# A change to a kernel

A Trainium2 kernel in Tile. Each change is traced through the code before it is run; then its result is given, and at the end why.

## The inputs

From the reference program:

~~~python
D_MODEL = 1024
BATCH = 1
SEQ = 2048
DEPTH = 1
D_INNER = D_MODEL
HEAD_DIM = 64
N_HEADS = D_INNER // HEAD_DIM
N_MIXERS = 2
GRID_W = 64
NA_ROWS = 8
NA_COLS = 16
NA_QBLOCK = 16
NA_KBLOCK = NA_QBLOCK + NA_COLS
DIL_PAIRS = ((128, 1), (512, 4), (2048, 16))
N_DIL_GROUPS = len(DIL_PAIRS)
RMS_EPS = 1e-6
NEG_INF = -1e30
kernel_name = "hybrid_natten_dilated_encoder"
_drawn_inputs = setup_inputs
def setup_inputs(seed: int = 0) -> dict:
    key = jax.random.key(seed)
    ks = jax.random.split(key, 10)
    f32 = jnp.float32
    n_in_a = 4 * D_INNER
    n_in_b = (3 * N_DIL_GROUPS + 1) * D_INNER
    return {
        "x": jax.random.normal(ks[0], (BATCH, SEQ, D_MODEL), f32),
        "norm_0": 1.0 + 0.02 * jax.random.normal(ks[1], (D_MODEL,), f32),
        "w_in_0": jax.random.normal(ks[2], (D_MODEL, n_in_a), f32) * D_MODEL ** -0.5,
        "rpb_0": 0.02 * jax.random.normal(ks[3], (N_HEADS, 2 * NA_ROWS - 1, 2 * NA_COLS - 1), f32),
        "w_out_0": jax.random.normal(ks[4], (D_INNER, D_MODEL), f32) * D_INNER ** -0.5,
        "norm_1": 1.0 + 0.02 * jax.random.normal(ks[5], (D_MODEL,), f32),
        "w_in_1": jax.random.normal(ks[6], (D_MODEL, n_in_b), f32) * D_MODEL ** -0.5,
        "w_out_1": jax.random.normal(ks[7], (D_INNER, D_MODEL), f32) * D_INNER ** -0.5,
        "norm_f": 1.0 + 0.02 * jax.random.normal(ks[8], (D_MODEL,), f32),
    }
def setup_inputs(seed=0):
    import zlib
    import numpy as np
    out = dict(_drawn_inputs(seed))
    spreads = {}
    factors = {'norm_0': 8.0, 'rpb_0': 24.106, 'norm_f': 8.985}
    for name, (base, spread) in spreads.items():
        noise = np.random.default_rng([zlib.crc32(name.encode()), seed]).standard_normal(out[name].shape)
        drawn = base * np.exp(spread * noise) if base else spread * noise
        out[name] = __import__('jax').numpy.asarray(drawn.astype(out[name].dtype))
    for name, factor in factors.items():
        out[name] = (out[name] * factor).astype(out[name].dtype)
    return out
~~~

## The kernel

This version passes the check below. Parts that the changes do not touch are left out, as marked.

~~~python
from contextlib import ExitStack
from types import SimpleNamespace
import numpy as np
import concourse.bass as bass
import concourse.tile as tile
from concourse import mybir
from concourse._compat import with_exitstack
from concourse.masks import make_identity
F32 = mybir.dt.float32
F32R = mybir.dt.float32r
BF16 = mybir.dt.bfloat16
I32 = mybir.dt.int32
# ... lines 13 to 16 left out
S, D, H, HD = 2048, 1024, 16, 64
ROWS, GW, KH, KW = 32, 64, 8, 16
NK = D // 128
NU = 4 * D // 256
NP = H // 2
EPS = 1e-6
ROOT = (0.703952253, 2.38924456)
ROOT_K = 2 * (2 * ROOT[0]) ** 2
NF_SCALE = -2 * ROOT[0] * 0.375 * ROOT_K ** 2
# ... lines 26 to 33 stand in the diff
TABLE_AT = {"mid": 0, "top": 1012, "end": 1748}
KINDS = {"q": 0, "k": 4, "v": 8, "g": 12}
def bias_tables(rpb):
    out = []
    for q0, k0, n in TABLES.values():
# ... lines 39 to 45 stand in the diff
                ok = (kr >= rs) & (kr < rs + KH) & (kc >= cs) & (kc < cs + KW)
                b = rpb[:, np.clip(kr - qr + KH - 1, 0, 2 * KH - 2), np.clip(kc - qc + KW - 1, 0, 2 * KW - 2)]
                got.append(np.where(ok, b, np.float32(NEG)).reshape(NP, 2, 32, -1))
            out.append(np.concatenate(got, axis=2).transpose(0, 2, 1, 3).reshape(NP, 128, -1))
    return np.concatenate(out, axis=2)
@with_exitstack
def build(ctx, tc, x, xr, xt, wg, bias, w_out, n0, nf, out):
    nc = tc.nc
    ctx.enter_context(tc.manual_schedule())
    dram = ctx.enter_context(tc.tile_pool(name="dram", bufs=1, space=DRAM))
    qd = [dram.tile([128, S], F32, name=f"qd{p}") for p in range(NP)]
    kd = [dram.tile([128, S], F32, name=f"kd{p}") for p in range(NP)]
    sgd = [dram.tile([128, S], F32, name=f"sgd{p}") for p in range(NP)]
    vd = [dram.tile([4, S, 128], F32, name=f"vd{u}") for u in range(2)]
    ogd = [dram.tile([128, 4, NP, 128], F32, name=f"ogd{T}") for T in range(4)]
# ... lines 61 to 64 left out
    def pool(name, bufs):
        p = ctx.enter_context(tc.tile_pool(name=name, bufs=bufs))
        return lambda shape, dt, nm: p.tile(shape, dt, name=nm, tag=name)
    one = ctx.enter_context(tc.tile_pool(name="one", bufs=1))
# ... lines 69 to 75 stand in the diff
    def vh(shape, dt, nm):
        if not vhalf:
# ... lines 78 to 83 stand in the diff
    pt = pool("pt", 1)
    mp = pool("mp", 10)
    ep = pool("ep", 2)
# ... lines 87 to 91 left out
    rbp = pool("rbp", 3)
    tiny = ctx.enter_context(tc.tile_pool(name="tiny", bufs=6))
# ... lines 94 to 99 left out
    for _ in range(8):
# ... lines 101 to 109 left out
    g0 = one.tile([128, NK], F32, name="g0")
    accs = [one.tile([128, 512], F32, name=f"acc{i}") for i in range(2)]
    nc.scalar.dma_start(g0, n0)
# ... lines 113 to 122 left out
    woh, wol = {}, {}
    quarters = {"B11": (0, 0), "B12": (0, 1), "B21": (1, 0), "B22": (1, 1)}
    def load_item(it):
        kind, a, b = it
# ... lines 127 to 135 left out
        kind, a, b = it
# ... lines 137 to 161 left out
    rows = {}
    def square(t, half, tile_):
        c = t // 4
        if c not in rows:
            rows[c] = tiny.tile([128, 8], F32, name="ss")
# ... lines 167 to 209 left out
    units_two = [(k, j) for j in range(3) for k in "kqg"]
# ... lines 211 to 217 left out
    end = len(halves)
# ... lines 219 to 234 left out
        kind, a, b = it
# ... lines 236 to 252 left out
        for _ in range(n):
# ... lines 254 to 264 left out
        while it in items[state["used"]:]:
# ... lines 266 to 273 left out
    def store(key, lag, f):
        n = len(later)
        while n and later[n - 1][0] > clock[0] + lag:
            n -= 1
        later.insert(n, (clock[0] + lag, key, f))
# ... lines 279 to 283 left out
    def must(*keys):
        assert all(k in written for k in keys), keys
        for n in range(len(later) - 1, -1, -1):
            if later[n][1] in keys:
                for _ in range(n + 1):
                    later.pop(0)[2]()
                break
# ... lines 291 to 294 left out
    def give(kind, hp, c, t, bank_=False):
        while sum(e[1][0] in "kqg" for e in later) > 1:
# ... lines 297 to 299 left out
        to, at = (lambda o: lay(kind, o), of(kind, t)) if bank_ else (lambda o: o, t)
# ... lines 301 to 340 left out
    def seven_products(us, c0, X1, also):
# ... lines 342 to 344 left out
        made, held = [0], []
# ... lines 346 to 373 left out
        def keep(n, home=None):
            kind = us[n][0]
            U[n, 1] = home or ep([128, 512], F32, "p1")
            nc.scalar.activation(lay(kind, U[n, 1]), of(kind, B[n, 1]), AF.Copy)
# ... lines 378 to 393 left out
        def scale_held():
# ... lines 395 to 397 left out
            held = None
# ... lines 399 to 488 left out
    def load_s(q, *js):
        for j in js:
            if q in vsp:
# ... lines 492 to 494 left out
                for i, t in enumerate(W[q, b]):
# ... lines 496 to 499 left out
    def split_s(q, *js):
        for j in js:
# ... lines 502 to 505 left out
            split_to(h, l, VR.pop((q, j)).rearrange("p (k c) -> p k c", c=256), None)
    def part_of_values(p, X, P, i):
        o = slice(i * 128, i * 128 + 128)
        for k in range(4):
            x, w = X[uses[P][1]][k], [a[:, k % 2] for a in W[w_of[P][k // 2]]]
            for m, (a, b) in enumerate(((x[0], w[0]), (x[0], w[1]), (x[1], w[0]))):
# ... lines 512 to 514 left out
    def stage_one():
        us = [("k", j) for j in range(4)] + [(k, j) for j in range(4) for k in "qg"]
        X1 = {f: [(xs([128, 512], F32R, "h"), xs([128, 512], F32R, "l")) for _ in range(4)]
              for f in ("B11", "B21", "B22")}
# ... lines 519 to 525 stand in the diff
                 "T4": [(mp, 512)] * 2 + [(qp, 512)] * 2 + [(vh, 512)] * 4}
        def load(f, *ks):
            for k in ks:
                load_x(0, f, k, land[f][k])
        def split(f, t, ks, scale=None):
            for k in ks:
                if f[0] == "T":
                    X1.setdefault(f, []).append(tuple(place_of(a) for a in slots[f][2 * k:2 * k + 2]))
                split_to(*X1[f][k], land[t][k], gain(scale, k) if isinstance(scale, str) else scale)
# ... lines 535 to 540 left out
        def square_rows(c, hs):
            for h in hs:
                t, j = 4 * c + h // 2, h % 2
                square(t, j, rows_in.pop((t, j)))
# ... lines 545 to 551 stand in the diff
                o = 512 * (b + h)
                nc.sync.dma_start(VS[f], wg[KINDS["v"] + 2 * u + a, :, o:o + 512])
        def value_sum(j, f):
# ... lines 555 to 558 left out
            if f in vsd:
                store(("vs", f, j), 3, lambda: nc.sync.dma_start(vsd[f][j], s))
        def value_split(j, f):
            h, l = ev([128, 512], F32R, "vsh"), ev([128, 512], F32R, "vsl")
            split_to(h, l, VS[f], None)
            for i, s in enumerate((h, l)):
                store(("vs", f, j, i), 5, lambda i=i, s=s: nc.sync.dma_start(vsp[f][j, i], s.bitcast(F32)))
        def ask_rows(m):
            more_rows[m] = xp([128, 512], F32, "row"), xp([128, 512], F32, "row")
            for j in range(2):
                nc.sync.dma_start(more_rows[m][j], xr[(8 + m) * 128:(9 + m) * 128, 512 * j:512 * j + 512])
        def square_more(m):
            for j, t in enumerate(more_rows.pop(m)):
# ... lines 572 to 577 left out
        seven = seven_products(us, 0, X1, None)[2]
        made = [0]
        def forms(to):
            while made[0] <= min(to, len(seq) - 1):
                seven.form(*seq[made[0]])
                made[0] += 1
        todo = {}
        def on(i, f, *a):
            todo.setdefault(i, []).append((f, a))
        then = []
        def step(i):
            n, P = seq[i]
            seven.product(n, P)
            now, then[:] = then[:], []
# ... lines 592 to 598 stand in the diff
                f(*a)
        def first_values(k, ts=(0, 1, 2, 3)):
            x = X1["B%d1" % (k // 4 + 1)][k % 4]
            h, l = W[0, k // 2][0][:, k % 2], W[0, k // 2][1][:, k % 2]
            for m, (a, b) in enumerate(((x[0], h), (x[0], l), (x[1], h))):
# ... lines 604 to 609 left out
        def sums(*ks):
            for k in ks:
                a, b, c = land["x11"][k], land["x12"][k], land["x22"][k]
                nc.scalar.activation(b, b, AF.Copy, scale=gain("x12", k))
# ... lines 614 to 616 left out
        def sums4(*ks):
            for k in ks:
                d = land["x21"][k]
                nc.vector.scalar_tensor_tensor(d, d, gain("x21", k), land["x11"][k], op0=OP.mult, op1=OP.subtract)
        def first_out(n):
            kind, j = us[n]
            evac(kind, 2 * j, 0, seven.B[n, 2], then)
        parts_ = slice(0, 256), slice(256, 512)
        load_v0(0, 0, 0, cols=parts_[0], by=nc.scalar)
        load_x(0, "x11", 0, land["x11"][0], parts_[0])
        nc.scalar.activation(tiny.tile([128, 8], F32, name="t")[:, :1], ones[:, :1], AF.Sqrt)
        load_v0(0, 1, 0, cols=parts_[0])
        load_x(0, "x11", 0, land["x11"][0], parts_[1])
# ... lines 630 to 636 left out
        for n in range(2):
            seven.load(n, "A11", qp)
# ... lines 639 to 748 left out
        on(16, seven.sum, 1, "S4")
# ... lines 750 to 752 left out
        on(23, seven.scale_held)
        def ask_pair(a):
            spot = mkp([128, 3, 512], F32, "raw")
            for i, f in enumerate(("A21", "A22", "A11")):
                seven.load(a, f, lambda *_: spot[:, i])
        for a in (2, 4):
# ... lines 759 to 761 left out
            for f in ("A21", "A22", "A11"):
                on(d[1], seven.load, b, f)
            for i, n in ((2, a), (3, b)):
                on(d[i], seven.load, n, "A12")
            for i, n, f in ((4, a, "S1"), (4, a, "S2"), (5, b, "S1"), (5, b, "S2"), (6, a, "S3"), (7, b, "S3"), (8, a, "S4"), (9, b, "S4")):
                on(d[i], seven.sum, n, f)
        for n in range(E, len(us)):
            b = C + 7 * (n - E)
            d = (-9, -6 if n == E else -7, -7, -6, -5, -3)
            for f in ("A21", "A22", "A11"):
                on(b + d[0], seven.load, n, f)
            on(b + d[1], seven.load, n, "A12")
            for i, f in zip(d[2:], ("S1", "S2", "S3", "S4")):
                on(b + i, seven.sum, n, f)
# ... lines 776 to 788 left out
            for d, f in ((7, "S3"), (8, "S2")):
                on(C + 9 * j + d, value_split, j, f)
# ... lines 791 to 797 stand in the diff
                spot2 = mkp([128, 3, 512], F32, "spot")
                L2[f] = [spot2[:, k] for k in range(3)] + [lp([128, 512], F32, "land")]
            else:
                L2[f] = [(xp if f == "x21" else vh)([128, 512], F32, "land") for _ in range(4)]
# ... lines 802 to 806 left out
        def split2(f, x, *ks):
            for k in ks:
                X2.setdefault(f, []).append((xs([128, 512], F32R, "h"), xs([128, 512], F32R, "l")))
# ... lines 810 to 823 left out
        def give_v(u, t, p, add):
# ... lines 825 to 829 left out
            store(("v", u, t), 8, lambda: nc.sync.dma_start(dst, v.rearrange("p (h d) -> p h d", h=4)))
        def late_value(P, i):
# ... lines 832 to 837 left out
            if P in (6, 7):
                U = U2 if P == 6 else U3
                U[i] = (ev if P == 6 else xp)([128, 512], F32, "u%d" % P)
                nc.vector.tensor_tensor(U[i], p, U1[i], OP.add)
            else:
                give_v(int(P != 3), i if P == 4 else 4 + i, p, {5: U3, 4: U1, 3: U2}[P][i])
        plan = {
# ... lines 845 to 860 left out
            (3, 0): [(split_v, 0, 0, 0), (split_v, 0, 1, 0), (load_next, "x12"), (load_v0, 0, 0, 2), (load_v0, 0, 1, 2)],
# ... lines 862 to 865 left out
        for P in (6, 7, 5, 4, 3):
# ... lines 867 to 873 left out
    def stage_two():
        x12, x11, x21 = L2["x12"], L2["x11"], L2["x21"]
        x22 = [xp([128, 512], F32, "land") for _ in range(4)]
# ... lines 877 to 879 left out
        slots = {"T2": [(mp, 512)] * 8,
                 "T3": [(sp, 512)] * 2 + sixth[:5] + [(qp, 512)],
                 "T4": [(vh, 512)] * 4 + [(mp, 512)] * 2 + [sixth[5], (lp, 512)]}
        OW = {}
        def out_rows(k):
            def g():
                if k % 2:
# ... lines 887 to 894 stand in the diff
            return g
        def out_sum(k, f):
# ... lines 897 to 901 left out
        def out_split(k, f):
            def g():
# ... lines 904 to 906 left out
                for i, s in enumerate((h, l)):
                    store(("ow", f, k, i), 5, lambda i=i, s=s: nc.sync.dma_start(wod[f][:, k, i], s.bitcast(F32)))
            return g
        def o(k, *fs):
            return [(out_sum if f[0] == "+" else out_split)(k, "T" + f[-1]) for f in fs]
        sums_at = {}
        for k in range(4):
            n = 2 * k - 8
            for i, f in enumerate([out_rows(k), None, *o(k, "+1", "=1", "+3", "=3", "+2", "=2", "+4", "=4")]):
                if f:
                    sums_at[n + i // 7, i % 7] = f
        def also(n, i):
            if (n, i) in sums_at:
                sums_at[n, i]()
            if n == 0:
# ... lines 922 to 936 stand in the diff
            nc.vector.scalar_tensor_tensor(to, ps, 0.5, u, op0=OP.mult, op1=OP.add)
        def give_v(u, t, ps, add):
            v = ev([128, 512], F32, "v")
            half(v, ps, add)
            dst = vd[u].rearrange("h n d -> n h d")[t * 128:t * 128 + 128]
# ... lines 942 to 947 stand in the diff
                    B[Q, i] = B[P, i]
# ... lines 949 to 955 stand in the diff
            elif P == 6:
                U2[i] = ev([128, 512], F32, "u2")
                half(U2[i], ps, U1[i])
            elif P == 7:
                U3[i] = xp([128, 512], F32, "u3")
                half(U3[i], ps, U1[i])
            elif P == 5:
                give_v(1, 12 + i, ps, U3[i])
            elif P == 4:
                give_v(1, 8 + i, ps, U1[i])
# ... lines 966 to 971 left out
        def sum3(*ks):
            for k in ks:
                T3[k] = xs([128, 512], F32, "t3")
                nc.vector.tensor_tensor(T3[k], x22[k], x12[k], OP.subtract)
# ... lines 976 to 979 left out
        def sum1(*ks):
            for k in ks:
                nc.vector.tensor_tensor(x12[k], x12[k], x11[k], OP.subtract)
# ... lines 983 to 985 left out
        def form(f, x, *ks):
            for k in ks:
# ... lines 988 to 991 left out
                X2.setdefault(f, []).append((h, l))
                split_to(h, l, x[k], None)
        all4 = (0, 1, 2, 3)
        plan = {
            (1, 0): [(split_v, 0, 0, 2), (split_v, 0, 1, 2)],
            (1, 1): [(split_v, 0, 0, 3), (split_v, 0, 1, 3), (norm, "x12", x12, *all4)],
# ... lines 998 to 1007 left out
            (7, 0): [(form, "T1", x12, 0, 1)],
            (7, 1): [(split_s, "S1", 0, 1)],
            (7, 2): [(split_s, "S1", 2, 3), (form, "T1", x12, 2, 3)],
# ... lines 1011 to 1024 left out
        for P in (1, 2, 6, 7, 5, 4, 3):
# ... lines 1026 to 1036 left out
    def projections():
        for n, (kind, j, ph, c) in enumerate(halves):
            state["half"] = n
            w = (KINDS[kind] + j, ph)
            for a in range(2):
                if n == len(halves) - 5 and a == 0:
                    for k in range(RES_EARLY):
# ... lines 1044 to 1053 stand in the diff
                give(kind, 2 * j + a, c, p, True)
# ... lines 1055 to 1075 stand in the diff
        def queries():
            QT[p, T] = qp([128, 512], F32, "q")
# ... lines 1078 to 1134 stand in the diff
            for s in range(2):
                places[half, s] = both[s][:, 256 * half:256 * half + WIDE * n]
            for h in range(4):
# ... lines 1138 to 1154 stand in the diff
            for s in range(2):
                o = 2 * half + s
                nc.scalar.activation(xs_[s], xs_[s], AF.Exp, bias=st[:, o:o + 1], scale=-1.0,
                                     accum_out=st[:, 4 + o:5 + o])
    def normalise(i, both=False, between=None):
        st = ST.pop(i)
        nc.vector.reciprocal(st[:, 8:12], st[:, 4:8])
        _, T, quad = pairs[i]
# ... lines 1163 to 1169 stand in the diff
                    nc.scalar.activation(t, t, AF.Copy, scale=st[:, o:o + 1])
                else:
                    nc.gpsimd.tensor_scalar(t, t, st[:, o:o + 1], 1.0, op0=OP.mult, op1=OP.mult)
        if between:
# ... lines 1174 to 1180 stand in the diff
            ph = [bank(512, f"ph{h}") for h in range(2)]
            at = (2 - b) * k
            for quad in range(2):
                for half in range(2):
                    for s in range(2):
                        for h in range(2):
                            q = slice(64 * h, 64 * h + 64)
                            o = s * 256 + half * 128 + quad * 64
                            nc.tensor.transpose(ph[h][:k, o:o + 64], X[quad, half, s][q, at:at + k], ident[q, q])
            for h in range(2):
                o, i_ = t[:k, b, :, h::2], ph[h][:k].rearrange("p (s n c) -> p s n c", s=2, c=64)
                if h:
# ... lines 1193 to 1203 stand in the diff
        for strip in range(8):
            for g0, g1 in [(0, 2), (2, 3)] if strip == 1 else [(max(strip - 1, 0), min(strip + 2, 8))]:
# ... lines 1206 to 1211 left out
                                     moving, start=strip == 0, stop=strip == 7, skip_group_check=True)
        del VT[p, T]
# ... lines 1214 to 1220 stand in the diff
    late = {}
    def late_loads():
        for j in range(2):
            nc.sync.dma_start(accs[j], bass.AP(tensor=nf.tensor, offset=nf.offset + 512 * j,
                                               ap=[[0, 128], [1, 512]]))
            store(("nf", j), 36, lambda j=j: nc.scalar.activation(accs[j], accs[j], AF.Copy, scale=float(D) ** 0.5 * NF_SCALE))
        late["nf"] = accs
    RES, G, Y = {}, {}, {}
    tiles = S // 128
    def og_ready(n):
        T = n // 4
        return all(("og", p, T) in written and clock[0] - stored_at[p, T] >= 12 for p in range(NP))
    def load_og(n):
        T, i = divmod(n, 4)
        must(*[("og", p, T) for p in range(NP)])
        G[n] = t = wp([128, NK, 128], F32, "ograw")
        nc.sync.dma_start(t, ogd[T][:, i])
    def load_res(n, j):
        RES[n, j] = rbp([128, 512], F32, "xr")
        nc.sync.dma_start(RES[n, j], x[n * 128:n * 128 + 128, 512 * j:512 * j + 512])
    def split_og(n):
        t = G[n]
        state["event"] = clock[0]
        h, l = wp([128, NK, 128], F32R, "gh"), wp([128, NK, 128], F32R, "gl")
        for j in range(2):
            s = slice(4 * j, 4 * j + 4)
            nc.scalar.activation(h[:, s], t[:, s], AF.Copy)
            nc.vector.tensor_tensor(l[:, s], t[:, s], h[:, s].bitcast(F32), OP.subtract)
        G[n] = [(h[:, i], l[:, i]) for i in range(NK)]
    squared = [0]
    def add_rows(n, j, ps):
        xr = RES.pop((n, j))
# ... lines 1253 to 1257 left out
        if n == tiles - 1:
# ... lines 1259 to 1261 left out
            for k, s in enumerate(cut):
# ... lines 1263 to 1324 left out
    def run_roots(most=99):
        while roots and most and (roots[0][0] <= clock[0] or ended[0]):
            most -= 1
            _, n, root, scale, send = roots.pop(0)
            root()
            rooted.append((n, scale, send))
    def run_scales():
        while rooted:
            n, scale, send = rooted.pop(0)
            scale()
            store(("y", n), 18, send)
    turns_ = [(0, 0), (1, 0), (2, 0), (0, 1), (1, 1), (2, 1), (3, 0), (3, 1)]
    place = {}
    for k, (n, j) in enumerate(turns_):
        place.setdefault(n, k)
    ready = dict(loaded=2, split=1, res=RES_EARLY)
    def rows_due():
        n = ready["split"]
        return (n < ready["loaded"] and "turn" in ready and place[n] <= ready["turn"] + 3 and now() - late["loaded_at"][n] >= 40 \
                and sum(1 if hasattr(g, "rearrange") else 2 for g in G.values()) <= 6)
    def split_rows():
        n = ready["split"]
        if rows_due():
            split_og(n)
            ready["split"] += 1
            return True
    def outputs():
# ... lines 1352 to 1355 left out
        def ahead(k, i=0):
            n = ready["loaded"]
            if n < PLAIN and place[n] <= k + 4 and og_ready(n):
                load_og(n)
# ... lines 1360 to 1365 left out
            if ended[0] and n < ready["loaded"] and place[n] <= k + 2 and now() - loaded_at[n] >= 28:
                split_og(n)
                ready["split"] += 1
        for k, (n, j) in enumerate(turns_):
            while n >= ready["loaded"]:
                ahead(k)
                if n >= ready["loaded"]:
                    yield None
            while n >= ready["split"]:
# ... lines 1375 to 1393 stand in the diff
                more_rows()
            add_rows(n, j, p)
# ... lines 1396 to 1398 left out
    PAIRS = [(n, n + 1) for n in range(PLAIN, tiles - 2, 2)] + [(tiles - 1, tiles - 2)]
# ... lines 1400 to 1403 left out
    def land(where, homes):
        for (f, k, i), h in zip(where, homes):
            TF.setdefault(f, [[None, None] for _ in range(4)])[k][i] = h
            nc.sync.dma_start(h.bitcast(F32), wod[f][:, k, i])
# ... lines 1408 to 1417 stand in the diff
        for f in ("A21", "A22"):
            load_rows_of(1, f, vh)
        for m in range(LEADERS):
            load_rest_of(m)
        land([("T2", k, i) for k in range(4) for i in range(2)], [a[k, 1] for k in range(4) for a in (woh, wol)])
        for f in ("A21", "A22"):
            load_rows_of(2, f, qp)
    def land_T4():
        land(parts7[17:], sixths() + [sp([128, 512], F32R, "t")])
# ... lines 1427 to 1433 stand in the diff
        src = A[m, uses[P][0]]
        F[m, P] = t = wp([128, 2, 512], F32R, "f")
        nc.scalar.activation(t[:, 0], src, AF.Copy)
        nc.vector.tensor_tensor(t[:, 1], src, t[:, 0].bitcast(F32), OP.subtract)
    def sum_rows(m, f):
        a, b, o = {"S1": ("A21", "A22", OP.add), "S2": ("S1", "A11", OP.subtract),
                   "S3": ("A11", "A21", OP.subtract), "S4": ("A12", "S2", OP.subtract)}[f]
        A[m, f] = xp([128, 512], F32, "s") if f in ("S1", "S2") else A[m, {"S3": "A21", "S4": "S2"}[f]]
        nc.vector.tensor_tensor(A[m, f], A[m, a], A[m, b], o)
    def load_rest_of(m):
        n = PAIRS[m][0]
        RES[n, 0] = rbp([128, 512], F32, "xr")
# ... lines 1446 to 1448 left out
    def second_p1(m, src):
        V[m] = rbp([128, 512], F32, "xp1")
        nc.scalar.activation(V[m], src, AF.Copy)
        add_rest(PAIRS[m][1], 1, V[m])
    def rows_product(m, P):
        n0, n1 = PAIRS[m]
        if P in (1, 6, 5):
# ... lines 1456 to 1458 left out
        t = F.pop((m, P))
        f = uses[P][1]
        for k in range(4):
            c = slice(k * 128, k * 128 + 128)
            xh, xl = TF[f][k]
            for i, (a, b) in enumerate(((0, xh), (0, xl), (1, xh))):
# ... lines 1465 to 1467 left out
        if P == 1:
            U[m, 1] = (xp if m == 2 else ep)([128, 512], F32, "p1")
# ... lines 1470 to 1472 left out
        elif P == 2:
            add_rows(n0, 0, B[m, 2])
        elif P in (6, 7):
            U[m, P] = xp([128, 512], F32, "u")
# ... lines 1477 to 1490 left out
    def rows_by_seven():
        for f, (r, c) in plain_of.items():
            TF[f] = [(woh[4 * r + k, c], wol[4 * r + k, c]) for k in range(4)]
# ... lines 1494 to 1500 left out
        def on(i, f, *a):
            todo.setdefault(i, []).append((f, a))
# ... lines 1503 to 1518 left out
        for i, s in enumerate(seq):
# ... lines 1520 to 1524 left out
        for i, (m, P) in enumerate(seq):
            rows_product(m, P)
            for d in sorted(todo):
                if d <= i:
                    for f, a in sorted(todo.pop(d), key=lambda e: e[0] is form_rows):
                        f(*a)
    cycles = len(order)
    dense, end_of_it = 13.5, 24
    amount = [dense] * 25
# ... lines 1534 to 1544 stand in the diff
    alive = [True]
    def feed(n, calm=0):
        credit[0] += n
        while credit[0] > 0 or credit[0] > -calm_debt and clock[0] - state["event"] < calm:
# ... lines 1549 to 1561 left out
    def later_loads(fs, lag, step):
        for k, f in enumerate(fs):
            store(("load",), lag + k * step, f)
    def all_loads():
        while any(e[1][0] == "load" for e in later):
            later.pop(0)[2]()
    def begin(m):
        all_loads()
        quiet[0] = False
        if m >= 1:
            later_loads([lambda: load_sg(*order[m - 1])], 1, 0)
        if m == cycles - 1:
            later_loads([land_first], 1.5, 0)
            later_loads([lambda f=f, i=i: load_rows_of(i, f) for i in ((2, 0, 1) if PLAIN <= 6 else (0, 1)) for f in ("A11", "A12")], 10, 0.5)
        if m == cycles:
            later_loads([land_rest], 4, 0)
        if m < cycles:
            later_loads([lambda: load_v(*order[m])], 4, 0)
# ... lines 1580 to 1587 stand in the diff
    make_x()
    for m in range(cycles + 1):
        a = amount[m] - 8
        begin(m)
        feed(HEAD)
        if m:
            due_here = []
            quiet[0] = True
            if a < 12 and m > 8 and m % 2:
                normalise(2 * m - 1, True, lambda: due_here.append(split_rows() or consume(1, turn=True)))
# ... lines 1598 to 1603 left out
            for k in range(3):
                if m == 1 and k == 2:
                    pass
                elif a > 12 or not any(due_here) and (k < 1 or k < 2 and m > 8 and m % 2 == 0):
                    got = split_rows()
                    due_here.append(got)
# ... lines 1610 to 1621 left out
        if m == cycles:
            all_loads()
            feed(6)
            while next(outs, 0) != 0:
# ... lines 1626 to 1647 left out
def kernel(**inputs):
# ... lines 1649 to 1651 left out
    xp = x.reshape(4, 8, 8, 8, D).transpose(0, 2, 1, 3, 4).reshape(S, D)
# ... lines 1653 to 1667 left out
    args = [nc.dram_tensor(f"in_{n}_dram", a.shape, mybir.dt.from_np(a.dtype), kind="ExternalInput").ap()
            for n, a in arrays.items()]
    args.append(nc.dram_tensor("out_0_dram", (S, D), F32, kind="ExternalOutput").ap())
# ... lines 1671 to 1675 left out
~~~

## The check

Each version is built for the chip and then run in the instruction-level simulator with its race detector on. The run must end, and the outputs must be finite and agree with the reference within bounds. A version can fail by a data race, a semaphore race, a deadlock, NaN or inf, wrong values, a read of memory that it has not written, or a refusal by the build. The simulator fills memory that was never written with NaN and refuses most reads of bytes that still belong to an earlier tile. Tile gives a tile its slot at its first write; tiles of one tag take their slots in the order in which the code first writes them, while other ready work may be reordered; a deadlock over slots is found when the kernel is built.

## Change 1, to the kernel above

~~~diff
--- before.py
+++ after.py
@@ -26,8 +26,8 @@
 NEG = -1e30
 RES_BUFS, RES_EARLY = 3, 1
 PLAIN = 4
-KEY_ROWS = [(0, 11), (4, 19), (12, 27), (20, 32)]
-HALF_ROWS = [[(0, 8), (0, 11)], [(0, 11), (4, 11)], [(0, 11), (4, 11)], [(0, 11), (4, 8)]]
+FRAME, TALL = [0, 4, 12, 17], 15
+HALF_ROWS = [[(0, 8), (0, 11)], [(0, 11), (4, 11)], [(0, 11), (4, 11)], [(3, 11), (7, 8)]]
 TABLES = {"mid": (8, 4, 11), "top": (0, 0, 8), "end": (28, 24, 8)}
 WIDE = 23
 FIRST = [0, 0, 1, 2, 3, 4, 5, 6]
@@ -39,7 +39,7 @@
         for quad in range(2):
             got = []
             for g in range(4 * quad, 4 * quad + 4):
-                qr, col, kr, c = np.ogrid[q0:q0 + 4, :8, k0:k0 + n, :WIDE]
+                qr, col, c, kr = np.ogrid[q0:q0 + 4, :8, :WIDE, k0:k0 + n]
                 qc, kc = g * 8 + col, 8 * FIRST[g] + c
                 rs = np.clip(qr - KH // 2, 0, ROWS - KH)
                 cs = np.clip(qc - KW // 2, 0, GW - KW)
@@ -69,7 +69,7 @@
     xs = pool("xs", 32)
     wp = pool("wp", 8)
     raw = pool("raw", 6)
-    kp = pool("kp", 2)
+    kp = pool("kp", 1)
     qp = pool("qp", 2)
     vp = pool("vp", 2)
     vhalf = []
@@ -78,6 +78,12 @@
             t = vp([128, 1024], dt, nm)
             vhalf.extend((t[:, :512], t[:, 512:]))
         return vhalf.pop(0)
+    khalf = []
+    def kh(shape, dt, nm):
+        if not khalf:
+            t = kp([128, 2048], dt, nm)
+            khalf.extend((t[:, :512], t[:, 1024:1536]))
+        return khalf.pop(0)
     sp = pool("sp", 2)
     xp = pool("xp", 8)
     mkp = pool("mkp", 1)
@@ -519,7 +525,7 @@
         spot = mkp([128, 3, 512], F32, "spot")
         land = {f: [p([128, n], F32, "land")[:, :512] for _ in range(4)]
                 for f, p, n in (("x22", xp, 512), ("x11", vh, 512))}
-        land["x12"] = [rbp([128, 512], F32, "land") for _ in range(2)] + [kp([128, 1024], F32, "land")[:, :512] for _ in range(2)]
+        land["x12"] = [rbp([128, 512], F32, "land") for _ in range(2)] + [kh([128, 512], F32, "land") for _ in range(2)]
         sixth = sixths()
         land["x21"] = [spot[:, k] for k in range(3)] + [lp([128, 512], F32, "land")]
         slots = {"T1": [(xs, 512)] * 8, "T2": [(mp, 512)] * 8, "T3": [(sp, 512)] * 2 + sixth,
@@ -545,7 +551,7 @@
         VS = {}
         def value_rows(j):
             spot = mkp([128, 3, 512], F32, "vs")
-            homes = [spot[:, k] for k in range(3)] + [kp([128, 1024], F32, "vs")[:, :512]]
+            homes = [spot[:, k] for k in range(3)] + [kh([128, 512], F32, "vs")]
             a, b = j % 2, j // 2
             for f, u, h in (("A21", 1, 0), ("A22", 1, 2), ("A11", 0, 0), ("A12", 0, 2)):
                 VS[f] = homes.pop()
@@ -592,7 +598,7 @@
             if i >= 2 * E:
                 seven.after(n, P, then)
             elif P == 1:
-                seven.keep(n, kp([128, 1024], F32, "p1")[:, :512] if n > 3 else accs[n - 2] if n > 1 else None)
+                seven.keep(n, kh([128, 512], F32, "p1") if n > 3 else accs[n - 2] if n > 1 else None)
             for f in now:
                 f()
             for f, a in todo.pop(i, ()):
@@ -791,7 +797,7 @@
         U1, U2, U3, VB = {}, {}, {}, {}
         def load_u1():
             for t in range(4):
-                U1[t] = accs[t] if t < 2 else ep([128, 512], F32, "u1") if t == 2 else kp([128, 1024], F32, "u1")[:, :512]
+                U1[t] = accs[t] if t < 2 else ep([128, 512], F32, "u1") if t == 2 else kh([128, 512], F32, "u1")
                 nc.sync.dma_start(U1[t], vu1[t])
         def load_next(f):
             if f == "x11":
@@ -887,8 +893,9 @@
                     spot = mkp([128, 3, 512], F32, "ow")
                     homes = [spot[:, i] for i in range(3)]
                 else:
+                    khalf.clear()
                     homes = [rbp([128, 512], F32, "ow") for _ in range(2)]
-                homes += [kp([128, 1024], F32, "ow")[:, :512] for _ in range(4 - len(homes))]
+                homes += [kh([128, 512], F32, "ow") for _ in range(4 - len(homes))]
                 for q, (r_, c_) in quarters.items():
                     OW[q] = homes.pop()
                     nc.sync.dma_start(OW[q], w_out[(4 * r_ + k) * 128:(4 * r_ + k + 1) * 128, c_ * 512:c_ * 512 + 512])
@@ -922,15 +929,15 @@
                 if i == 0:
                     load_ahead()
                 elif i == 1:
-                    for f in load_bias(0, 0):
+                    for f in load_bias(*order[0]):
                         f()
                 if i in (1, 2, 3, 4):
                     consume(1)
                 if i == 5:
                     consume(2)
                 if i == 3:
-                    load_k(0, 0)()
-                    load_q(0, 0)()
+                    load_k(*order[0])()
+                    load_q(*order[0])()
         ahead, run, _ = seven_products(units_two, 2, X2, also)
         U1, U2, U3, B = {}, {}, {}, {}
         def half(to, ps, u):
@@ -942,6 +949,8 @@
             written.add(("v", u, t))
             store(("v", u, t), 8, lambda: nc.sync.dma_start(dst, v.rearrange("p (h d) -> p h d", h=4)))
         def values_product(P, i):
+            if P == 1 and i == 2:
+                khalf.clear()
             if P in (1, 6, 5):
                 B[P, i] = bank(512, "pv")
                 for Q in {1: (2,), 6: (7, 4), 5: (3,)}[P]:
@@ -949,7 +958,7 @@
             ps = B[P, i]
             part_of_values(ps, X2, P, i)
             if P == 1:
-                U1[i] = ep([128, 512], F32, "u1") if i < 2 else kp([128, 1024], F32, "u1")[:, :512]
+                U1[i] = ep([128, 512], F32, "u1") if i < 2 else kh([128, 512], F32, "u1")
                 nc.scalar.activation(U1[i], ps, AF.Copy, scale=0.5)
             elif P == 2:
                 evac_v(0, 8 + i, ps)
@@ -1044,10 +1053,9 @@
                         load_res(*turns_[k])
                 if n == len(halves) - 1:
                     if a == 0:
-                        load_og(0)
-                        load_og(1)
+                        store(("ogl",), 20, lambda: (load_og(0), load_og(1)))
                     else:
-                        store(("og0",), 9, lambda: split_og(0))
+                        store(("og0",), 19, lambda: split_og(0))
                 consume(1)
                 p = yield from group(w, a, c, n)
                 state["event"] = clock[0]
@@ -1055,21 +1063,23 @@
             state["done_halves"] = n + 1
     KT, VT, QT, EM, SG = {}, {}, {}, {}, {}
     stored_at = {}
-    order = [(p, 0) for p in range(NP)] + [(p, T) for p in range(NP) for T in (1, 2)] + [(p, 3) for p in range(NP)]
+    order = [(p, T) for p in range(NP) for T in (1, 0)] + [(p, T) for p in range(NP - 2) for T in (2, 3)]
+    order += [(NP - 2, 2), (NP - 1, 2), (NP - 1, 3), (NP - 2, 3)]
     pairs = [(p, T, quad) for p, T in order for quad in range(2)]
-    lastp = {T: p for p, T in order}
-    def slot(T, p):
-        return 7 if p == lastp[T] else p - (p > lastp[T])
+    PARTS = {1: (4, 19, 8), 0: (0, 4, 0), 2: (12, 28, 0), 3: (28, 32, 0)}
     def load_k(p, T):
-        r0, r1 = KEY_ROWS[T]
-        n = (r1 - r0) * GW
-        must(*[("k", p, c) for c in range(r0 // 8, (r1 + 7) // 8)])
+        r0, r1, more = PARTS[T]
+        base = 12 * (T > 1)
+        a, b = r0 * GW, r1 * GW + more
+        must(*[("k", p, c) for c in range(a // 512, (b + 511) // 512)])
         def keys():
-            KT[p, T] = t = kp([128, 1024], F32, "kt")
-            more = 8 * (r1 < ROWS)
-            if not more:
-                nc.gpsimd.memset(t[:, n:n + 8], 0.0)
-            nc.sync.dma_start(t[:, :n + more], kd[p][:, r0 * GW:r1 * GW + more])
+            if T in (1, 2):
+                khalf.clear()
+                KT[p, T // 2] = (kp([128, 2048], F32, "kt") if p % 2 == 0 else mkp([128, 1536], F32, "kt"))[:, :1344]
+            t = KT[p, T // 2]
+            if T == 2:
+                nc.gpsimd.memset(t[:, 1280:1288], 0.0)
+            nc.sync.dma_start(t[:, a - base * GW:b - base * GW], kd[p][:, a:b])
         return keys
     def load_q(p, T):
         must(("q", p, T))
@@ -1078,57 +1088,52 @@
             nc.sync.dma_start(QT[p, T], qd[p][:, T * 512:T * 512 + 512])
         return queries
     def load_v(p, T):
-        r0, r1 = KEY_ROWS[T]
+        r0, r1 = FRAME[T], FRAME[T] + TALL
         must(*[("v", p // 4, t) for t in range(r0 // 2, (r1 + 1) // 2)])
         rows = vd[p // 4][p % 4].rearrange("(r c s) d -> c r s d", c=8, s=8)[:, r0:r1]
         VT[p, T] = t = vp([128, 1024], F32, "vt").rearrange("p (s d) -> p s d", s=8)
-        nc.sync.dma_start(t[:8 * (r1 - r0)], rows)
+        nc.sync.dma_start(t[:8 * TALL], rows)
     def load_sg(p, T):
         must(("g", p, T))
         SG[p, T] = sp([128, 512], F32, "sgt")
         nc.sync.dma_start(SG[p, T], sgd[p][:, T * 512:T * 512 + 512])
-    kinds_of = lambda T: {0: ("top", "mid"), 3: ("mid", "end")}.get(T, ("mid", "mid"))
+    kinds_of = {0: ("top", "mid"), 1: ("mid", "mid"), 2: ("mid", "mid"), 3: ("mid", "end")}
+    BRINGS = {0: "top", 1: "mid", 2: "mid", 3: "end"}
     def load_bias(p, T):
         fs = []
-        for kind in dict.fromkeys(kinds_of(T)):
-            w = 2 * WIDE * TABLES[kind][2]
-            for quad in range(2):
-                t = mp([128, 512], F32, "em")[:, :w]
-                for half in range(2):
-                    if kinds_of(T)[half] == kind:
-                        EM[p, T, quad, half] = [t[:, :w // 2], t[:, w // 2:]]
-                o = TABLE_AT[kind] + quad * w
-                fs.append(lambda t=t, o=o, w=w: nc.sync.dma_start(t, bias[p, :, o:o + w]))
-        if T == 1:
-            for quad in range(2):
-                for half in range(2):
-                    EM[p, 2, quad, half] = EM[p, 1, quad, half]
+        kind = BRINGS[T]
+        w = 2 * WIDE * TABLES[kind][2]
+        EM[p, T // 2, kind] = []
+        for quad in range(2):
+            t = mp([128, 512], F32, "em")[:, :w]
+            EM[p, T // 2, kind].append([t[:, :w // 2], t[:, w // 2:]])
+            o = TABLE_AT[kind] + quad * w
+            fs.append(lambda t=t, o=o, w=w: nc.sync.dma_start(t, bias[p, :, o:o + w]))
         return fs
     X, PT, ST = {}, {}, {}
-    def height(T):
-        return KEY_ROWS[T][1] - KEY_ROWS[T][0]
-    def by_column(t, half, T):
-        u, n = HALF_ROWS[T][half]
-        return t[:, :WIDE * height(T)].rearrange("p (c r) -> p c r", r=height(T))[:, :, u:u + n]
+    def by_column(t, rows):
+        return t[:, :WIDE * TALL].rearrange("p (c r) -> p c r", r=TALL)[:, :, rows[0]:rows[0] + rows[1]]
+    held = [None, None]
     def make_x():
         for half in range(2):
             for quad in range(2):
                 for s in range(2):
-                    X[quad, half, s] = xp([128, 512], F32, f"x{s}")
-        clear_x(0)
+                    X[quad, half, s] = t = xp([128, 512], F32, f"x{s}")[:, :24 * TALL]
+                    nc.gpsimd.memset(t, 0.0)
+            held[half] = HALF_ROWS[order[0][1]][half]
     def clear_x(T):
-        R = height(T)
+        stale = []
+        for half in range(2):
+            (u0, n0), (u1, n1) = held[half], HALF_ROWS[T][half]
+            held[half] = u1, n1
+            stale += [(half, a, b - a) for a, b in ((u0, min(u0 + n0, u1)), (max(u0, u1 + n1), u0 + n0)) if a < b]
         for quad in range(2):
-            for half, (u, n) in enumerate(HALF_ROWS[T]):
-                a, b = (0, u) if u else (n, R)
+            for half, a, n in stale:
                 for s in range(2):
-                    t = X[quad, half, s]
-                    nc.gpsimd.memset(t[:, WIDE * R:(WIDE + 1) * R], 0.0)
-                    if a < b:
-                        nc.gpsimd.memset(t[:, :WIDE * R].rearrange("p (c r) -> p c r", r=R)[:, :, a:b], 0.0)
+                    nc.gpsimd.memset(by_column(X[quad, half, s], (a, n)), 0.0)
     def scores(i, between=None):
         p, T, quad = pairs[i]
-        kt, qt = KT[p, T], QT[p, T]
+        kt, qt = KT[p, T // 2], QT[p, T]
         both = [bank(512, f"s{s}") for s in range(2)]
         places = {}
         for half, (u, n) in enumerate(HALF_ROWS[T]):
@@ -1138,17 +1143,18 @@
                 g = 4 * quad + h
                 for s in range(2):
                     a = slice(s * 64, s * 64 + 64)
-                    o = u * GW + 8 * FIRST[g]
+                    o = (FRAME[T] + u - 12 * (T > 1)) * GW + 8 * FIRST[g]
                     nc.tensor.matmul(places[half, s][h * 32:h * 32 + 32], qt[a, g * 64 + half * 32:g * 64 + half * 32 + 32],
                                      kt[a, o:o + n * GW].rearrange("p (r c) -> p r c", c=GW)[:, :, :WIDE],
                                      start=True, stop=True, skip_group_check=True)
         ST[i] = st = tiny.tile([128, 12], F32, name="st")
         for half, (u, n) in enumerate(HALF_ROWS[T]):
-            xs_ = [by_column(X[quad, half, s], half, T) for s in range(2)]
-            flat = lambda t: t.rearrange("p (r c) -> p r c", c=WIDE)
+            xs_ = [by_column(X[quad, half, s], HALF_ROWS[T][half]) for s in range(2)]
+            table = EM[p, T // 2, kinds_of[T][half]][quad]
             for s in range(2):
                 o = 2 * half + s
-                nc.vector.tensor_tensor_reduce(xs_[s].rearrange("p c r -> p r c"), flat(places[half, s]), flat(EM[p, T, quad, half][s]), -1.0, 1e38,
+                nc.vector.tensor_tensor_reduce(xs_[s], places[half, s].rearrange("p (r c) -> p c r", c=WIDE),
+                                               table[s].rearrange("p (c r) -> p c r", c=WIDE), -1.0, 1e38,
                                                OP.add, OP.min, st[:, o:o + 1])
             if between and half == 0:
                 between()
@@ -1163,7 +1169,7 @@
         for half in range(2):
             for s in range(2):
                 o = 8 + 2 * half + s
-                t = by_column(X[quad, half, s], half, T)
+                t = by_column(X[quad, half, s], HALF_ROWS[T][half])
                 if both and half:
                     nc.vector.tensor_scalar(t, t, st[:, o:o + 1], None, op0=OP.mult)
                 elif both and s:
@@ -1174,7 +1180,7 @@
             between()
     def turns(m):
         p, T = order[m]
-        k = 8 * (KEY_ROWS[T][1] - KEY_ROWS[T][0])
+        k = 8 * TALL
         PT[m] = pt([128, 3072], F32, "pta")
         t = PT[m].rearrange("p (s b n c) -> p b s n c", s=2, b=3, c=64)
         for b in range(3):
@@ -1193,11 +1199,11 @@
                     nc.vector.tensor_copy(o, i_)
                 else:
                     nc.scalar.activation(o, i_, AF.Copy)
-        if m + 1 < cycles and order[m + 1][0] == 0 and order[m + 1][1] in (1, 3):
+        if m + 1 < cycles:
             clear_x(order[m + 1][1])
     def values(m):
         p, T = order[m]
-        k = 8 * (KEY_ROWS[T][1] - KEY_ROWS[T][0])
+        k = 8 * TALL
         o = bank(512, "o")
         vt = VT[p, T]
         t = PT.pop(m)
@@ -1214,7 +1220,7 @@
         og = ev([128, 512], F32, "og")
         nc.vector.tensor_tensor(og, o, SG.pop((p, T)), OP.mult)
         def keep():
-            nc.sync.dma_start(ogd[T][:, :, slot(T, p)], og.rearrange("p (i q) -> p i q", i=4))
+            nc.sync.dma_start(ogd[T][:, :, p], og.rearrange("p (i q) -> p i q", i=4))
             written.add(("og", p, T))
             stored_at[p, T] = clock[0]
         store(("og", p, T), 4, keep)
@@ -1375,19 +1381,17 @@
                 split_og(ready["split"])
                 ready["split"] += 1
             p = bank(512, "po")
-            who = {slot(n // 4, q): q for q in range(NP)}
             for i in range(NK):
                 gh, gl = G[n][i]
-                q = who[i]
-                while (q, j) not in woh:
+                while (i, j) not in woh:
                     consume(1, True)
                 if k < 6 and i % 2 == 0:
                     consume(1)
-                nc.tensor.matmul(p, gh, woh[q, j], start=(i == 0), stop=False)
+                nc.tensor.matmul(p, gh, woh[i, j], start=(i == 0), stop=False)
                 yield 1
-                nc.tensor.matmul(p, gl, woh[q, j], start=False, stop=False)
+                nc.tensor.matmul(p, gl, woh[i, j], start=False, stop=False)
                 yield 1
-                nc.tensor.matmul(p, gh, wol[q, j], start=False, stop=(i == NK - 1))
+                nc.tensor.matmul(p, gh, wol[i, j], start=False, stop=(i == NK - 1))
                 yield 1
                 ahead(k, i)
             while k >= ready["res"]:
@@ -1408,10 +1412,11 @@
     parts7 = [(f, k, i) for f in ("T3", "T1", "T4") for k in range(4) for i in range(2)]
     def land_first():
         spot = mkp([128, 3, 512], F32R, "t")
-        land(parts7[:10], [spot[:, i] for i in range(3)] + [kp([128, 1024], F32R, "t")[:, :512]] +
+        land(parts7[:9], [spot[:, i] for i in range(3)] +
              [mp([128, 512], F32R, "t") for _ in range(4)] + [p([128, 512], F32R, "t") for p in (sp, lp)])
     def land_rest():
-        land(parts7[10:17], [kp([128, 1024], F32R, "t")[:, :512]] + [mp([128, 512], F32R, "t") for _ in range(6)])
+        khalf.clear()
+        land(parts7[9:17], [kh([128, 512], F32R, "t") for _ in range(2)] + [mp([128, 512], F32R, "t") for _ in range(6)])
         for f in ("A21", "A22"):
             load_rows_of(0, f, vh)
     def land_T2():
@@ -1427,7 +1432,7 @@
     def load_rows_of(m, f, home=None):
         n, half = PAIRS[m][int(f[1]) - 1], int(f[2]) - 1
         T, i = divmod(n, 4)
-        must(*[("og", p, T) for p in range(NP) if slot(T, p) // 4 == half])
+        must(*[("og", p, T) for p in range(NP) if p // 4 == half])
         A[m, f] = (home or raw)([128, 512], F32, "raw")
         nc.sync.dma_start(A[m, f].rearrange("p (k q) -> p k q", k=4), ogd[T][:, i, 4 * half:4 * half + 4])
     def form_rows(m, P):
@@ -1534,11 +1539,9 @@
     first = 16
     amount[0] -= first / 2
     amount[1] += first
-    for m in range(8, 24):
-        amount[m] += 1.5 if m % 2 == 0 else -1.5
     calm_debt = 3
     HEAD = 5
-    amount += [(96 * (12 - len(units_two)) + 48 * PLAIN - sum(amount) - first - end_of_it) / (cycles - 25)] * (cycles - 25) + [end_of_it]
+    amount += [(96 * (12 - len(units_two)) + 48 * PLAIN - sum(amount) - first - end_of_it) / (cycles - 25)] * (cycles - 25) + [end_of_it - 6]
     fill = projections()
     outs = outputs()
     credit = [0.0]
@@ -1580,8 +1583,7 @@
         if m + 1 < cycles:
             nx = order[m + 1]
             later_loads([load_q(*nx), load_k(*nx)], 7, 5)
-            if (*nx, 0, 0) not in EM:
-                later_loads(load_bias(*nx), 3, 1.5)
+            later_loads(load_bias(*nx), 3, 1.5)
     stage_one()
     stage_two()
     attending[0] = True
~~~

### Trace

1. Hunks in order.
- Constants: `KEY_ROWS` gives way to `FRAME`, `TALL = 15`; T=3 rows become (3,11),(7,8).
- `bias_tables`: table order becomes (c r).
- `kp` goes from 2 to 1 buffer; `kh` hands out `t[:, :512]` and `t[:, 1024:1536]` of a [128,2048] tile.
- Landing buffers, value rows, kept products, `U1` and `OW` use `kh`, with three `khalf.clear()` calls.
- Stage two preloads `order[0]`; `load_og(0)`, `load_og(1)` and `split_og(0)` are delayed.
- New `order`, `PARTS`, shared `KT[p, T // 2]` in `kp` or `mkp`, and `EM` by kind.
- `make_x`, `clear_x`, `by_column`, `scores`, `normalise`, `turns`, `values` use height 15.
- `slot` goes; `land_first` takes 9 parts, `land_rest` 8; the amounts change.

2. Space. `kp` held 2 × 4096 bytes and now holds 1 × 8192. The `mkp` key tile has 1536 floats, as many as [128,3,512]. No growth.

3. Does every key read fall on written columns? For p with T=1, `a`=256 and `b`=19·64+8=1224. T=0 then writes 0 to 256 of the same tile. T=1's highest read is (4+4)·64+48+10·64+22=1222; its lowest is 256. T=0's highest read is 48+640+22=710, in bytes brought by T=1. For T=2 the base is 12: columns 0 to 1024 are loaded, and its highest read is 256+48+640+22=966. T=3 adds 1024 to 1280. Its second half starts at (17+7-12)·64+48=816 and ends at 816+448+22=1286, below the memset's 1288. Its slice stops at 1328, below 1344. All keys are covered.

4. Key tile lifetimes. Even p uses `kp`, odd p `mkp`. `load_k(*nx)` for (2,1) runs during (1,0), when KT[0,0] was last read one cycle earlier. (7,0) to (0,2) changes pool, as does (5,3) to (6,2). The tail is (6,2),(7,2),(7,3),(6,3): (7,2) replaces KT[5,1] after (5,3), and (6,3) completes KT[6,1], still held. `land_first` at m=31 takes `mkp` after (7,3), index 30; `land_rest` at m=32 takes `kp` after (6,3), index 31. The swapped tail closes this.

5. Are projected inputs ready when `must` asserts? `load_k(*nx)` is called immediately in `begin`. (0,1) needs k chunks 0 to 2; `units_two` starts with k, j=0, and the call sits in the n == 0 block. The earlier hazard is (6,1), index 12: k chunk 2 of p=6 is needed at `begin(11)`, where the old order needed it at `begin(19)`. Amounts through m=10 sum to 5.5+29.5+9·13.5=156.5 turns, with 48 per half, so three halves are finished. The order of `halves` is left out; a k half placed in the first three suffices. The old order had (6,1) before (6,2), which needed more kinds. This is a residual risk.

6. `load_og` asserts `og` for T=0. (7,0) is index 15, so its values come in cycle 16 and its store fires 4 clocks later. The last half starts at turn 240; amounts through m=16 total 35+15·13.5=237.5. With a lag of 20 the load lands near turn 260. `split_og(0)` is queued 24 turns after that half's start, with lag 19, so at about 43: after the load at 20 and before the half ends at 48. The lags agree with the new order.

7. X stale rows. Start is T=1 with (0,11),(4,11) over full zeros of 24·15=360. To T=0: rows 8 to 11 of half 0 and 11 to 15 of half 1 are cleared. Back to T=1: half 1 rows 0 to 4. T=2 to 3: rows 0 to 3 and rows 4 to 7. T=3 to 2: half 0 rows 11 to 14. T=1 to 2 clears nothing, since the rows agree. The 24th column, 345 to 360, is never written again after `make_x`. `clear_x` follows the transposes in `turns`, and Tile orders the GpSimd memset after those reads. GpSimd touches SBUF only, so the Trainium skill's bar on its PSUM access is met.

8. Score arithmetic. `places` holds (r c), permuted to (c r); `table[s]` is (c r) with `WIDE * n`. Kinds match heights: top 8, mid 11, end 8. `np.ogrid` unpacks `c, kr` in the new axis order, and the reshape to 32 keeps query rows first. The output is [23, n] with row pitch 15. One input is in PSUM and one in SBUF, which the PSUM page's limit of one PSUM tensor input allows. T=3: 17+3=20 for query rows 24 to 27 and 17+7=24 for the end table. T=0 needs keys 0 to 8 and 0 to 11. Correct.

9. Transposes and values. `k`=120: `at` is 240, 120, 0, covering 360 columns exactly. V loads 8·15=120 partitions in (c r) order from `FRAME`, T=3 being rows 17 to 32. Rows where X is zero meet finite V. No unwritten partition is read under `[:k]`.

10. Bias tiles. T=1 and T=2 bring mid, T=0 and T=3 the other kind, two `mp` tiles each. The tail (6,2),(7,2),(7,3),(6,3) holds at most 8 of 10. At m=31 the p=7 pair of kinds is finished, so 4 remain and `land_first` adds 4. `land_rest` adds 6 when the last 4 are done, total 10. `EM[6, 1, "mid"]` survives from (6,2) to (6,3).

11. Does pairing in `kh` create a slot cycle? By call order: x12 takes two halves; kept units 4 and 5 two (`ask_pair` goes to a=4, so E is 6); value rows four; `load_u1` one. Then `values_product` clears the leftover at i == 2 and takes two. `out_rows` clears at even k: k=0 takes two, k=1 one, k=2 clears and takes two, k=3 one; `keys()` clears again. In `out_rows`, the ten entries of each k end at n+1, before the next k, so each tile frees in time. Successive value rows also pass through the one `mkp` slot, which already makes each set end before the next.

12. The tighter points are unit 4, which now needs both x12 halves free, and the first value rows, which need both kept units free. The last reads of those stand in left-out lines. Nothing printed shows a reader emitted after the write that awaits it.

13. The landing lists. `land_first` has 3+4+2=9 homes for `parts7[:9]`, `land_rest` 2+6=8 for 9 to 17. `slot` formerly gave 7 to p=7 and p to the rest, hence the identity, so `ogd[T][:, :, p]`, `woh[i, j]` and `p // 4` keep the layout. `load_rows_of(2, "A12")` at m=31 needs (7,2), index 29, stored by cycle 31. Amounts number 25+7+1=33, matching `cycles + 1`; the 6 turns taken off the end are finished by `feed(6)` and the `outs` drain.

14. Weighing: no printed line leads to a fault. The riskiest new access is the single-slot `kp` shared in halves; the `khalf.clear()` calls and the alternation `if p % 2 == 0` close its visible part. The remaining doubts are a slot deadlock in stage one and the early k chunk of p=6. The forecast is a pass.

Verdict before the run: it passes the check (chance of passing: 77 in 100).

### Result

The version passed the check. It also gave the right result on a Trainium2 chip.

## Why change 1 passed

A near version deadlocked:

~~~text
DeadlockException: Deadlock detected!
Tile ow_4413 (needed by I-4414, InstDMACopy from kernel.py::900) is waiting for a slot of tag 'kp' of pool 'kp' (bufs=1); all of that tag's slots are held by ow_4088.
If the tiles on a line above must be live at the same time, raise bufs= for their tag or give some of them another tag.
  line 1677, in kernel: with tile.TileContext(nc) as tc:
~~~

From that version to this one:

~~~diff
--- before.py
+++ after.py
@@ -894,4 +894,5 @@
                     homes = [spot[:, i] for i in range(3)]
                 else:
+                    khalf.clear()
                     homes = [rbp([128, 512], F32, "ow") for _ in range(2)]
                 homes += [kh([128, 512], F32, "ow") for _ in range(4 - len(homes))]
@@ -1066,7 +1067,4 @@
     order += [(NP - 2, 2), (NP - 1, 2), (NP - 1, 3), (NP - 2, 3)]
     pairs = [(p, T, quad) for p, T in order for quad in range(2)]
-    lastp = {T: p for p, T in order}
-    def slot(T, p):
-        return 7 if p == lastp[T] else p - (p > lastp[T])
     PARTS = {1: (4, 19, 8), 0: (0, 4, 0), 2: (12, 28, 0), 3: (28, 32, 0)}
     def load_k(p, T):
@@ -1223,5 +1221,5 @@
         nc.vector.tensor_tensor(og, o, SG.pop((p, T)), OP.mult)
         def keep():
-            nc.sync.dma_start(ogd[T][:, :, slot(T, p)], og.rearrange("p (i q) -> p i q", i=4))
+            nc.sync.dma_start(ogd[T][:, :, p], og.rearrange("p (i q) -> p i q", i=4))
             written.add(("og", p, T))
             stored_at[p, T] = clock[0]
@@ -1384,17 +1382,15 @@
                 ready["split"] += 1
             p = bank(512, "po")
-            who = {slot(n // 4, q): q for q in range(NP)}
             for i in range(NK):
                 gh, gl = G[n][i]
-                q = who[i]
-                while (q, j) not in woh:
+                while (i, j) not in woh:
                     consume(1, True)
                 if k < 6 and i % 2 == 0:
                     consume(1)
-                nc.tensor.matmul(p, gh, woh[q, j], start=(i == 0), stop=False)
+                nc.tensor.matmul(p, gh, woh[i, j], start=(i == 0), stop=False)
                 yield 1
-                nc.tensor.matmul(p, gl, woh[q, j], start=False, stop=False)
+                nc.tensor.matmul(p, gl, woh[i, j], start=False, stop=False)
                 yield 1
-                nc.tensor.matmul(p, gh, wol[q, j], start=False, stop=(i == NK - 1))
+                nc.tensor.matmul(p, gh, wol[i, j], start=False, stop=(i == NK - 1))
                 yield 1
                 ahead(k, i)
@@ -1437,5 +1433,5 @@
         n, half = PAIRS[m][int(f[1]) - 1], int(f[2]) - 1
         T, i = divmod(n, 4)
-        must(*[("og", p, T) for p in range(NP) if slot(T, p) // 4 == half])
+        must(*[("og", p, T) for p in range(NP) if p // 4 == half])
         A[m, f] = (home or raw)([128, 512], F32, "raw")
         nc.sync.dma_start(A[m, f].rearrange("p (k q) -> p k q", k=4), ogd[T][:, i, 4 * half:4 * half + 4])
~~~

The easiest place to break was `out_rows` in stage two, where `kh` hands out halves of the single `kp` slot. Odd k takes one half and even k takes two, because `homes` already holds three places or two.

Without the clear, and starting with `khalf` empty, k=0 uses both halves of one tile and k=1 takes the first half of a second tile. At k=2 the first `kh` returns that second tile's leftover half, and the second `kh` opens a third tile. `homes.pop()` then writes the third tile first. It needs the only slot while the second tile still has a half to be written and read by the later lines of the same k, so neither can go on.

The near version's message fits this: `ow_4413`, needed by a DMA, waits for tag `kp` (bufs=1), held by `ow_4088`. Both are `ow` tiles; likely they are the k=2 and k=1 tiles, since the message gives no k.

`khalf.clear()` in the even branch discards the leftover, so both k=2 homes share one fresh tile. The earlier tile then ends with k=1's readers, whose entries finish at n+1, before k=2 starts at n+2. The rule, a slot taken at first write and tiles of one tag written in code order, is stated with the check; the message shows the wait.

The trace in hindsight. The forecast was right. Step 11 decided it: it found that `out_rows` clears at even k and that each k's ten entries end before the next, though it did not work out the split pair that the clear prevents.

Step 4 is false in "KT[0,0] was last read one cycle earlier": (0,0) is entry 1 of `order` and (1,0) entry 3, two apart. Step 7 lists "T=1 to 2 clears nothing", but that transition never occurs: (7,0) is followed by (0,2), and T=0 to 2 clears half 1's rows 0 to 4. Step 1 miscounts with "three `khalf.clear()` calls": the diff adds four, in `out_rows`, `values_product`, `keys` and `land_rest`.

The pass settles step 5's early key chunk for p=6 and step 12's stage-one slots. Both rested on left-out lines, as did E = 6. The correct chip run is separate evidence.

To carry over. When one pool slot is handed out in halves, check at each group of takers whether a leftover half ties the old tile to a group that also opens a new one, and which of the two is written first.
